# A change to a kernel

A Trainium2 kernel in raw Bass. Each change is traced through the code before it is run; then its result is given, and at the end why.

## The inputs

From the reference program:

~~~python
D_MODEL = 1024
BATCH = 1
SEQ = 1024
DEPTH = 1
DEC_BATCH = 8
DEC_SEQ = 8
PAST_LEN = 1024
PAGE_SIZE = 128
D_MIX = D_MODEL
H_DIFF = 4
QK_HEAD_DIM = D_MIX // 16
V_HEAD_DIM = 2 * QK_HEAD_DIM
DIFF_WIDTH = H_DIFF * V_HEAD_DIM
A_GROUPS = 4
A_WIDTH = D_MIX - DIFF_WIDTH
A_GROUP_DIM = A_WIDTH // A_GROUPS
CHUNK = 128
Q_COLS = H_DIFF * 2 * QK_HEAD_DIM
K_COLS = Q_COLS
V_COLS = DIFF_WIDTH
IN_COLS = Q_COLS + K_COLS + V_COLS + 2 * A_WIDTH
D_FF = 11 * D_MODEL // 4
CONV_W = 3
REL_BUCKETS = 32
REL_MAX_EXACT = REL_BUCKETS // 2
REL_MAX_DIST = 128
Q_BLOCK = 128
NORM_EPS = 1e-6
SUBLN_EPS = 1e-5
NEG_INF = -1e30
kernel_name = "hymba_diffattn_chunkmlp_convffn_step"
_drawn_inputs = setup_inputs
def setup_inputs(seed: int = 0) -> dict:
    key = jax.random.key(seed)
    ks = jax.random.split(key, 32)
    f = jnp.float32
    n_pages = PAST_LEN // PAGE_SIZE
    n_pool = (DEC_BATCH * n_pages * 5) // 4
    def nrm(k, shape, scale=1.0):
        return jax.random.normal(k, shape, f) * scale
    def gain(k, shape):
        return 1.0 + 0.05 * jax.random.normal(k, shape, f)
    page_table = jax.random.permutation(ks[5], n_pool)[:DEC_BATCH * n_pages]
    page_table = page_table.reshape(DEC_BATCH, n_pages).astype(jnp.int32)
    return {
        "x_prompt": nrm(ks[0], (BATCH, SEQ, D_MODEL)),
        "x_sample": nrm(ks[1], (DEC_BATCH, DEC_SEQ, D_MODEL)),
        "cache_k": nrm(ks[2], (DEPTH, n_pool, PAGE_SIZE, H_DIFF, 2 * QK_HEAD_DIM)),
        "cache_v": nrm(ks[3], (DEPTH, n_pool, PAGE_SIZE, H_DIFF, V_HEAD_DIM)),
        "state_conv": nrm(ks[4], (DEPTH, DEC_BATCH, CONV_W - 1, 2 * D_FF)),
        "page_table": page_table,
        "rel_bias": nrm(ks[6], (REL_BUCKETS, H_DIFF), 0.5),
        "norm_mix_pre": gain(ks[7], (DEPTH, D_MODEL)),
        "norm_mix_post": gain(ks[8], (DEPTH, D_MODEL)),
        "norm_ffn_pre": gain(ks[9], (DEPTH, D_MODEL)),
        "norm_ffn_post": gain(ks[10], (DEPTH, D_MODEL)),
        "w_in": nrm(ks[11], (DEPTH, D_MODEL, IN_COLS), D_MODEL ** -0.5),
        "lambda_q1": nrm(ks[12], (DEPTH, QK_HEAD_DIM), 0.1),
        "lambda_k1": nrm(ks[13], (DEPTH, QK_HEAD_DIM), 0.1),
        "lambda_q2": nrm(ks[14], (DEPTH, QK_HEAD_DIM), 0.1),
        "lambda_k2": nrm(ks[15], (DEPTH, QK_HEAD_DIM), 0.1),
        "subln_gain": gain(ks[16], (DEPTH, V_HEAD_DIM)),
        "sgu_ln_gain": gain(ks[17], (DEPTH, A_WIDTH)),
        "sgu_ln_bias": nrm(ks[18], (DEPTH, A_WIDTH), 0.02),
        "w_spatial": nrm(ks[19], (DEPTH, A_GROUPS, CHUNK, CHUNK), CHUNK ** -0.5),
        "b_spatial": 1.0 + nrm(ks[20], (DEPTH, A_GROUPS, CHUNK), 0.02),
        "w_out": nrm(ks[21], (DEPTH, D_MIX, D_MODEL), D_MIX ** -0.5),
        "w_up": nrm(ks[22], (DEPTH, D_MODEL, 2 * D_FF), D_MODEL ** -0.5),
        "conv_w": nrm(ks[23], (DEPTH, CONV_W, 2 * D_FF), CONV_W ** -0.5),
        "conv_b": nrm(ks[24], (DEPTH, 2 * D_FF), 0.02),
        "w_down": nrm(ks[25], (DEPTH, D_FF, D_MODEL), D_FF ** -0.5),
    }
def setup_inputs(seed=0):
    import zlib
    import numpy as np
    out = dict(_drawn_inputs(seed))
    spreads = {}
    factors = {'lambda_q2': 64.0,
     'sgu_ln_bias': 2.993,
     'b_spatial': 15.268,
     'conv_b': 3.468,
     'lambda_q1': 4.275,
     'subln_gain': 5.384}
    for name, (base, spread) in spreads.items():
        noise = np.random.default_rng([zlib.crc32(name.encode()), seed]).standard_normal(out[name].shape)
        drawn = base * np.exp(spread * noise) if base else spread * noise
        out[name] = __import__('jax').numpy.asarray(drawn.astype(out[name].dtype))
    for name, factor in factors.items():
        out[name] = (out[name] * factor).astype(out[name].dtype)
    return out
~~~

## The kernel

This version passes the check below. Parts that the changes do not touch are left out, as marked.

~~~python
import math
from contextlib import ExitStack
import numpy as np
import concourse.bass as bass
from concourse import mybir
ALU = mybir.AluOpType
ACT = mybir.ActivationFunctionType
AX = mybir.AxisListType
F32 = mybir.dt.float32
F32R = mybir.dt.float32r
I32 = mybir.dt.int32
P = 128
D = 1024
KD = D // P
SEQ = 1024
# ... lines 16 to 21 stand in the diff
FF = 2816
JF = FF // P
AW = 512
AG = 4
# ... lines 26 to 30 left out
LINE = 3 * P - 1
def rows(s):
    return P if s < STEPS - 1 else NS
def cols(s):
    return slice(NS + P * s, NS + P * (s + 1)) if s < STEPS - 1 else slice(0, NS)
# ... lines 36 to 69 left out
def _program(ctx, nc, x_prompt, x_sample, cache_k, cache_v, state_conv, page_table, rel_bias,
             norm_mix_pre, norm_mix_post, norm_ffn_pre, norm_ffn_post, w_in,
             lambda_q1, lambda_k1, lambda_q2, lambda_k2, subln_gain, sgu_ln_gain, sgu_ln_bias,
             w_spatial, b_spatial, w_out, w_up, conv_w, conv_b, w_down,
# ... lines 74 to 76 left out
    def at(name, offset, shape, dt=F32):
        return nc.alloc_sbuf_tensor_at(name, shape, dt, offset=BASE + offset)
    class Region:
        def __init__(self, start, end):
            self.at, self.end = start, end
        def put(self, name, shape, dt=F32):
            t = at(name, self.at, shape, dt)
            self.at += (int(np.prod(shape[1:])) * 4 + 31) // 32 * 32
# ... lines 85 to 93 stand in the diff
    gain = keep.put("gain", [P, D])
    sub_gain = keep.put("sub_gain", [P, DV])
    small = keep.put("small", [P, 256])
    neg_half = small[:, 0:1]
    ssq = small[:, 16:32]
    rstd = small[:, 32:48]
# ... lines 100 to 121 left out
    rstd2 = small[:, 190:199]
    mean_sq2 = small[:, 200:209]
# ... lines 124 to 129 stand in the diff
    select_sb = keep.put("select_sb", [P, 66])
    sq_hi, sq_lo, sk_hi, sk_lo = (at(n, 2 * ACT_BYTES + 1024 + 1024 * i, [P, H, NS], F32R)
                                  for i, n in enumerate(("sq_hi", "sq_lo", "sk_hi", "sk_lo")))
    R0 = keep.at
    proj = Region(R0, TOP)
    qT = proj.put("qT", [P, H, NTOK])
    kT = proj.put("kT", [P, H, NTOK])
    R1 = proj.at
    uT = proj.put("uT", [P, AG, NTOK])
    va = proj.put("va", [P, STEPS, AW])
    R2 = proj.at
    GC = 256
# ... lines 142 to 205 left out
    s_sq = at("s_sq", TAIL, [P, H * NS])
    s_rs = at("s_rs", TAIL + 1024, [P, H * NS])
    s_ms = at("s_ms", TAIL + 3072, [P, H * NS])
    s_out = at("s_out", TAIL + 2048, [P, H * NS])
    pages = smp.put("pages", [1, NB * NPAGE], I32)
    prj = Region(R0, TOP)
    wo_raw = prj.put("wo_raw", [P, 2, D])
    wo_hi = prj.put("wo_hi", [P, KD, D], F32R)
    wo_lo = prj.put("wo_lo", [P, KD, D], F32R)
    x_res = prj.put("x_res", [P, 2, D])
    y_nrm = prj.put("y_nrm", [P, 2, D])
    x_mid = prj.put("x_mid", [P, 2, D])
    x2_nrm = prj.put("x2_nrm", [P, 2, D])
# ... lines 219 to 227 stand in the diff
    x_back = at("x_back", W0, [P, 3, D])
    wd_raw = ffn.put("wd_raw", [P, 2, D])
    wd_hi = ffn.put("wd_hi", [P, 2, D], F32R)
    wd_lo = ffn.put("wd_lo", [P, 2, D], F32R)
# ... lines 232 to 246 stand in the diff
    dve_step, pool_step = sem("dve_step"), sem("pool_step")
    steps = {id(dve_step): 0, id(pool_step): 0}
    def own_step(eng, step):
        steps[id(step)] += 1
        eng.wait_ge(step, steps[id(step)])
    x_loaded = [sem(f"x_loaded{i}") for i in range(3)]
    gain_loaded = sem("gain_loaded")
    const_ready = sem("const_ready")
    ssq_ready = sem("ssq_ready")
    rstd_ready = sem("rstd_ready")
# ... lines 257 to 260 left out
    w_loaded = [sem(f"w_loaded{i}") for i in range(2)]
# ... lines 262 to 270 left out
    vn_ready = sem("vn_ready")
    gate_loaded = sem("gate_loaded")
# ... lines 273 to 278 stand in the diff
    ws_hi_ready = sem("ws_hi_ready")
    ws_lo_ready = sem("ws_lo_ready")
# ... lines 281 to 322 left out
    k_out = [k_prompt[0, 0, P * s:P * (s + 1)].rearrange("t h d -> t (h d)") for s in range(STEPS - 1)] + \
            [k_sample[0].rearrange("b t h d -> (b t) (h d)")]
# ... lines 325 to 331 stand in the diff
            jobs += [(kind, g, half, 0, s) for s in range(STEPS)]
        else:
            jobs += [(kind, g, half, f, c) for f in range(2) for c in range(3)]
# ... lines 335 to 349 left out
    QB = SEQ // P
# ... lines 351 to 385 left out
    wo_lo_ready = sem("wo_lo_ready")
# ... lines 387 to 390 left out
    ynrm_ready = sem("ynrm_ready")
    xmid_ready = sem("xmid_ready")
    xmid_stored = [sem(f"xmid_stored{i}") for i in range(2)]
    st_loaded = sem("st_loaded")
    cw_loaded = sem("cw_loaded")
    st_turned = sem("st_turned")
    st_taken = sem("st_taken")
# ... lines 398 to 403 left out
    wu_lo_ready = sem("wu_lo_ready")
    wd_loaded = [sem(f"wd_loaded{i}") for i in range(2)]
    wd_hi_ready = sem("wd_hi_ready")
    wd_lo_ready = sem("wd_lo_ready")
    up_ready = sem("up_ready")
# ... lines 409 to 415 stand in the diff
    g_hi_ready = sem("g_hi_ready")
    g_lo_ready = sem("g_lo_ready")
    down_ready = sem("down_ready")
    ybank_free = sem("ybank_free")
    cs_kept = sem("cs_kept")
    cs_stored = sem("cs_stored")
    fout_ready = sem("fout_ready")
    y_stored = sem("y_stored")
    OUT_BASE = 16 * len(GROUPS)
    UP_BASE = OUT_BASE + 16 * KD // 2
    NIT = JF // 2
    YJ = 2 * STEPS
# ... lines 428 to 433 left out
    def load_smp_bias(eng):
        eng.wait_ge(line_stored, 16)
        eng.wait_ge(sbias_zero, 1)
        for b2 in range(2):
            for h in range(H):
                for m in range(2):
                    r = 64 * b2 + 16 * h + 8 * m
                    base = h * P * LINE + P - 1
# ... lines 442 to 445 left out
    def load_w(sp, p):
        kind, half = GROUPS[p // 2]
        c0 = W_COL[kind] + GC * half
        src = w_in[0, 512 * (p % 2):512 * (p % 2 + 1), c0:c0 + GC].rearrange("(k p) c -> p k c", p=P)
# ... lines 450 to 463 left out
    def _(sp):
# ... lines 465 to 481 left out
        for i, n in enumerate(v_jobs):
            kind, g, half, f, s = jobs[n]
# ... lines 484 to 502 left out
        for b in range(NB):
            for p in range(NPAGE):
# ... lines 505 to 507 left out
                sp.dma_start(kpage[:, p, :], cache_k[0, bass.ds(page, 1)].rearrange("a t h d -> t (a h d)")).then_inc(kp_loaded[p // 4], 16)
            if b >= VR:
                sp.wait_ge(pv_ready, (b - VR) // 2 + 1)
            for p in range(NPAGE):
                page = sp.value_load(pages[0:1, NPAGE * b + p:NPAGE * b + p + 1], min_val=0, max_val=n_pool - 1)
                sp.dma_start(vpage[:, b % VR, p, :], cache_v[0, bass.ds(page, 1)].rearrange("a t h d -> t (a h d)")).then_inc(vp_loaded[b % VR], 16)
        sp.wait_ge(sout_lo_ready, 1)
        sp.dma_start(gain[:], norm_mix_post[0:1, :].to_broadcast([P, D])).then_inc(gain_loaded, 16)
        sp.dma_start(gain2[:], norm_ffn_pre[0:1, :].to_broadcast([P, D])).then_inc(gain_loaded, 16)
        for k in range(KD):
# ... lines 518 to 523 stand in the diff
                    sp.wait_ge(xmid_ready, t - 1)
                sp.dma_start(x_res[0:rows(t), t % 2, :], x_tiles[t]).then_inc(xres_loaded[t % 2], 16)
            if t >= 1:
                sp.wait_ge(xmid_ready, t)
                sp.dma_start(mid_dram[t - 1, 0:rows(t - 1), :], x_mid[0:rows(t - 1), (t - 1) % 2, :]).then_inc(xmid_stored[(t - 1) % 2], 16)
# ... lines 529 to 546 stand in the diff
            for e in range(2):
                if not first:
                    sp.wait_ge(wd_lo_ready, 2 * i + e - 1)
                sp.dma_start(wd_raw[:, e, :], w_down[0, bass.ds(2 * P * i + P * e, P), :]).then_inc(wd_loaded[e], 16)
        iterations(sp, load_ffn)
        sp.wait_ge(up_ready, 4 * NIT)
        for t in range(STEPS + 1):
            if t < STEPS:
                if t >= 3:
                    sp.wait_ge(fout_ready, t - 2)
                sp.dma_start(x_back[0:rows(t), t % 3, :], mid_dram[t, 0:rows(t), :]).then_inc(x_loaded[t % 3], 16)
            if t >= 1:
                sp.wait_ge(fout_ready, t)
                dst = y_prompt[0, P * (t - 1):P * t, :] if t < STEPS else y_sample.rearrange("b t d -> (b t) d")
                sp.dma_start(dst, y_acc[0:rows(t - 1), t - 1, :]).then_inc(y_stored, 16)
        for q in range(6):
            sp.wait_ge(st_taken, 6 + q + 1)
# ... lines 564 to 570 stand in the diff
    @block.scalar
    def _(act):
# ... lines 573 to 580 left out
        for b in range(NB):
            o = slice(DS * b, DS * (b + 1))
            act.dma_start(ws_bd[o, :, o], w_spatial[0, :, 0:DS, 0:DS].rearrange("g t s -> t g s")).then_inc(gate_loaded, 16)
            act.dma_start(bs_smp[:, :, b, :], b_spatial[0:1, :, 0:DS].to_broadcast([P, AG, DS])).then_inc(gate_loaded, 16)
        def xt_hi(s):
            for h in range(2):
                act.wait_ge(xt_ready, 2 * s + h + 1)
                src = PS[:, (2 * s + h) % 8, :].rearrange("p (k t) -> p k t", k=4)[:, :, 0:rows(s)]
# ... lines 589 to 610 left out
        nc.scalar.copy(wsT_hi[:], wsT[:]).then_inc(ws_hi_ready, 1)
        nc.scalar.copy(wbT_hi[:], wbT[:]).then_inc(ws_hi_ready, 1)
        split = 1
        for n, (kind, g, half, f, c) in enumerate(jobs):
# ... lines 615 to 617 left out
            if kind not in ON_ACT:
                continue
            act.wait_ge(job_ready, n + 1)
            if kind == "va":
                nc.scalar.activation(va[0:rows(c), c, GC * half:GC * half + GC], PS[0:rows(c), n % 8, 0:GC],
# ... lines 623 to 630 stand in the diff
                    act.wait_ge(krow_stored[c % 2], 16 * (c // 2))
                nc.scalar.copy(k_rows[0:rows(c), c % 2, :], PS[0:rows(c), n % 8, :]).then_inc(act_took, 1)
                act.wait_ge(act_took, took[n][1])
                act.dma_start(k_out[c], k_rows[0:rows(c), c % 2, :]).then_inc(krow_stored[c % 2], 16)
        def gate_hi(s):
            act.wait_ge(gate_mul, s + 1)
            nc.scalar.copy(act_hi[:, 4:8, cols(s)], g_sum[:, s % 2, :, 0:rows(s)]).then_inc(gate_hi_ready, 1)
        for s in range(STEPS):
# ... lines 639 to 641 left out
            nc.scalar.copy(vn_hi[0:rows(s), s % 2, :], va[0:rows(s), s, :]).then_inc(vn_hi_ready, 1)
# ... lines 643 to 666 left out
        def exponent(i):
            for m in range(2):
# ... lines 669 to 672 left out
                src = PS[:, 2 * m:2 * m + 2, :].rearrange("p a b -> p (a b)")[:, 0:w]
# ... lines 674 to 749 left out
        def x2_hi(t):
            for h in range(2):
                act.wait_ge(xt_ready, 2 * STEPS + 2 * t + h + 1)
                src = PS[:, 4 + (2 * t + h) % 4, :].rearrange("p (k t) -> p k t", k=4)[:, :, 0:rows(t)]
# ... lines 754 to 768 left out
        def ffn_act(i, first, last):
            def split(t, ahead):
                n = 4 * i + t + ahead
                act.wait_ge(w_loaded[(t + ahead) % 2], UP_BASE + 8 * (n - (t + ahead) % 2) + 16)
                if ahead == 2:
                    act.wait_ge(up_ready, 4 * i + t + 1)
                nc.scalar.copy(wu_hi[:, (t + ahead) % 2], wu_raw[:, (t + ahead) % 2]).then_inc(wu_hi_ready, 1)
            if first:
# ... lines 777 to 780 left out
            act.wait_ge(hsp_ready, 2 * i + 2)
            for t in range(4):
# ... lines 783 to 798 stand in the diff
                    act.wait_ge(tap_ready, 4 * i + t + 1)
                    nc.scalar.activation(conv[:, 0, :], conv[:, 0, :], ACT.Silu).then_inc(silu_ready, 1)
                else:
                    act.wait_ge(prod_ready, 2 * i + e + 1)
                    if not first:
                        act.wait_ge(down_ready, YJ * i)
                    nc.scalar.copy(g_hi[:, e, :], conv[:, 1, :]).then_inc(g_hi_ready, 1)
                    if t == 1:
                        for k in range(2):
                            act.wait_ge(wd_loaded[k], 16 * i + 16)
                            nc.scalar.copy(wd_hi[:, k, :], wd_raw[:, k, :]).then_inc(wd_hi_ready, 1)
        iterations(act, ffn_act)
        for t in range(STEPS):
            r = rows(t)
            act.wait_ge(ybank_free, YJ * (NIT - 1) + 2 * t + 4)
            if t >= 1:
                act.wait_ge(ssq_ready, 2 * STEPS + t)
            nc.scalar.activation(conv[0:r, 0, 0:D], y_acc[0:r, t, :], ACT.Square, accum_out=ssq[0:r, t:t + 1]).then_inc(ssq_ready, 1)
    @block.gpsimd
    def _(pool):
        nc.gpsimd.memset(ident[:], 0.0).then_inc(const_ready, 1)
        pool.wait_ge(const_ready, 1)
        nc.gpsimd.affine_select(out=ident[:], in_=ident[:], compare_op=ALU.not_equal, fill=1.0, base=0,
                                pattern=[[-1, P]], channel_multiplier=1).then_inc(const_ready, 1)
# ... lines 823 to 828 stand in the diff
            nc.gpsimd.tensor_scalar(mean_sq[0:n, i:i + 1], src, scale, eps, ALU.mult, ALU.add).then_inc(pool_step, 1)
            own_step(pool, pool_step)
            nc.gpsimd.tensor_tensor(dst, mean_sq[0:n, i:i + 1], neg_half[0:n], ALU.pow).then_inc(done_sem, 1)
        for s in range(STEPS):
            r = rows(s)
            pool.wait_ge(ssq_ready, s + 1)
            root(ssq[0:r, s:s + 1], rstd[0:r, s:s + 1], s, r, 1.0 / D, EPS, rstd_ready)
        for i, w in enumerate((wsT, wbT)):
            pool.wait_ge(ws_taken, i + 1)
            n = P if i == 0 else NS
            nc.gpsimd.affine_select(out=w[:], in_=w[:], compare_op=ALU.is_ge, fill=0.0, base=0,
# ... lines 840 to 873 left out
        nc.gpsimd.memset(y_acc[:], 0.0).then_inc(yacc_zero, 1)
        pool.wait_ge(st_taken, 6)
        pool.wait_ge(cw_taken, 1)
        def ffn_pool(i, first, last):
            if not first:
                pool.wait_ge(tap_ready, 4 * i)
                pool.wait_ge(hs_ready, 4 * i)
                keep_states(i - 1)
            nc.gpsimd.tensor_copy(cwi[:], cw[:, :, :, bass.ds(2 * i, 2)]).then_inc(cwi_ready, 1)
            for half in range(2):
# ... lines 884 to 896 stand in the diff
            c = slice(t, t + 1)
# ... lines 898 to 903 stand in the diff
        dve.wait_ge(setup_loaded, 16 * 7)
        dve.wait_ge(rep_ready, 1)
        for h in range(H):
            nc.vector.tensor_copy(rel_rep[0:BUCKETS, h, :], rel_sb[:, h:h + 1].to_broadcast([BUCKETS, P])).then_inc(rep_ready, 1)
        nc.vector.tensor_tensor(lam_prod[:], lam_in[:, 0:2, :], lam_in[:, 2:4, :], ALU.mult).then_inc(lam_step, 1)
        nc.vector.tensor_scalar(sub_gain[:], sub_gain[:], 1.0 - LAM_INIT, None, ALU.mult).then_inc(lam_step, 1)
        dve.wait_ge(lam_step, 2)
        dve.wait_ge(const_ready, 3)
        nc.vector.tensor_reduce(lam_sum, lam_prod[:], AX.X, ALU.add).then_inc(lam_step, 1)
# ... lines 913 to 915 left out
        dve.wait_ge(gain_loaded, 16)
        def xt_lo(s):
            for h in range(2):
                src = PS[:, (2 * s + h) % 8, :].rearrange("p (k t) -> p k t", k=4)[:, :, 0:rows(s)]
# ... lines 920 to 951 left out
        def center(s):
            r = rows(s)
            dve.wait_ge(ln_rstd_ready, s + 1)
            nc.vector.tensor_scalar(va[0:r, s, :], va[0:r, s, :], ln_mv[0:r, s, 0:1], ln_rstd[0:r, s:s + 1],
                                    ALU.subtract, ALU.mult).then_inc(vc_ready, 1)
        for n, (kind, g, half, f, c) in enumerate(jobs):
# ... lines 958 to 964 left out
                            center(s - 1)
                    center(STEPS - 1)
# ... lines 967 to 975 stand in the diff
                if v_row >= 4:
                    dve.wait_ge(rows_stored[v_row % 4], 16 * (v_row // 4))
# ... lines 978 to 1142 left out
        def x2_lo(t):
            for h in range(2):
                dve.wait_ge(xt_hi_ready, 2 * STEPS + 2 * t + h + 1)
                src = PS[:, 4 + (2 * t + h) % 4, :].rearrange("p (k t) -> p k t", k=4)[:, :, 0:rows(t)]
                dst = cols(t)
                nc.vector.tensor_tensor(act_lo[:, 4 * h:4 * h + 4, dst], src, act_hi[:, 4 * h:4 * h + 4, dst].bitcast(F32),
                                        ALU.subtract).then_inc(xt_lo_ready, 1)
        for t in range(STEPS + 1):
            if t < STEPS:
# ... lines 1152 to 1160 left out
                nc.vector.tensor_tensor(x_mid[0:r, t % 2, :], y_nrm[0:r, t % 2, :], x_res[0:r, t % 2, :], ALU.add).then_inc(xmid_ready, 1)
                dve.wait_ge(rstd_ready, STEPS + t + 1)
                if t >= 2:
                    dve.wait_ge(xt_ready, 2 * STEPS + 2 * (t - 1))
                nc.vector.scalar_tensor_tensor(x2_nrm[0:r, t % 2, :], x_mid[0:r, t % 2, :], rstd3[0:r, t:t + 1], gain2[0:r, :],
                                               ALU.mult, ALU.mult).then_inc(nrm_ready, 1)
            if t >= 1:
                x2_lo(t - 1)
        for q in range(6):
            dve.wait_ge(st_turned, q + 1)
            n = min(8, 2 * JF - 8 * q)
# ... lines 1172 to 1185 stand in the diff
                nc.vector.tensor_tensor(wu_lo[:, q], wu_raw[:, q], wu_hi[:, q].bitcast(F32), ALU.subtract).then_inc(wu_lo_ready, 1)
            if first:
                split(0, 0)
                split(1, 0)
# ... lines 1190 to 1216 stand in the diff
                        for k in range(2):
                            dve.wait_ge(wd_hi_ready, 2 * i + k + 1)
                            nc.vector.tensor_tensor(wd_lo[:, k, :], wd_raw[:, k, :], wd_hi[:, k, :].bitcast(F32), ALU.subtract).then_inc(wd_lo_ready, 1)
        dve.wait_ge(xt_lo_ready, 2 * STEPS + 2 * STEPS)
        for bank in (6, 7):
# ... lines 1222 to 1247 stand in the diff
        for h in range(H):
            pe.wait_ge(rep_ready, h + 2)
            nc.tensor.matmul(PS[:, 4 + h, 0:LINE], rel_rep[:, h, :], lines_sb[:], start=True, stop=True).then_inc(line_ready, 1)
        for s in range(STEPS):
            pe.wait_ge(nrm_ready, s + 1)
            for h in range(2):
# ... lines 1254 to 1258 left out
                for k in range(4):
                    mm = nc.tensor.transpose(PS[:, j % 8, P * k:P * k + rows(s)],
                                             x_nrm[0:rows(s), s % 2, P * (4 * h + k):P * (4 * h + k + 1)],
                                             ident[0:rows(s), 0:rows(s)])
                mm.then_inc(xt_ready, 1)
        pe.wait_ge(gate_loaded, 16 * (4 + 2 * NB))
        pe.wait_ge(xt_lo_ready, 2 * STEPS)
        for i, (w, n) in enumerate(((ws_nat, P), (ws_bd, NS))):
            for g in range(AG):
# ... lines 1268 to 1273 stand in the diff
                group = g
                pe.wait_ge(w_lo_ready, 2 * g + 2)
            if n >= 8:
                pe.wait_ge(*took[n - 8])
            if kind == "krow":
                if c == 0:
                    pe.wait_ge(*last_k_took)
                for h in range(H):
                    mm = nc.tensor.transpose(PS[0:rows(c), n % 8, P * h:P * h + P], kT[:, h, cols(c)], ident[:])
            else:
                if kind in ("va", "v"):
                    out, stat, mov = PS[:, n % 8, 0:GC], wide(c), slice(0, GC)
# ... lines 1286 to 1293 stand in the diff
                    mm = nc.tensor.matmul(out, lhs, rhs, start=(i == 0), stop=(i == len(pairs) - 1))
            mm.then_inc(job_ready, 1)
# ... lines 1296 to 1298 left out
        for s in range(STEPS):
# ... lines 1300 to 1304 left out
            for g in range(AG):
                vs = slice(P * g, P * g + P)
                for i, (a, w) in enumerate(((vn_hi, th), (vn_hi, tl), (vn_lo, th))):
                    mm = nc.tensor.matmul(PS[:, 4 + s % 2, P * g:P * g + r], a[0:r, s % 2, vs], w[:, g, :],
                                          start=(i == 0), stop=(i == 2))
            mm.then_inc(gated, 1)
        def scores(i):
# ... lines 1312 to 1317 left out
            for m in range(2):
# ... lines 1319 to 1322 left out
                for c in range(0, w, 512):
# ... lines 1324 to 1326 left out
                    for j, (a, b) in enumerate(((q_hi, k_hi), (q_hi, k_lo), (q_lo, k_hi))):
                        mm = nc.tensor.matmul(out[:, 0:e - c], a[d, h % 2, qs], b[d, h % 2, c:e],
                                              start=(j == 0), stop=(j == 2 and b0 >= e))
                    if b0 < e:
                        t = slice(b0 - (w - 2 * P), e - (w - 2 * P))
                        for j, b in enumerate((bias_hi, bias_lo)):
                            mm = nc.tensor.matmul(out[:, b0 - c:e - c], identr[:], b[:, h, t], start=False, stop=(j == 1))
# ... lines 1334 to 1431 left out
        def turn_x2(t):
            pe.wait_ge(nrm_ready, STEPS + t + 1)
            for h in range(2):
# ... lines 1435 to 1437 left out
                for k in range(4):
                    mm = nc.tensor.transpose(PS[:, 4 + j % 4, P * k:P * k + rows(t)],
# ... lines 1440 to 1444 left out
        for t in range(STEPS):
# ... lines 1446 to 1449 left out
            for half in range(2):
                parts = [(a, w, k) for k in range(KD) for a, w in ((act_hi, wo_hi), (act_hi, wo_lo), (act_lo, wo_hi))]
                for j, (a, w, k) in enumerate(parts):
                    mm = nc.tensor.matmul(PS[:, 2 * (t % 2) + half, :], a[:, k, wide(t)], w[:, k, 512 * half:512 * half + 512],
# ... lines 1454 to 1460 left out
        for q in range(6):
            n = min(8, 2 * JF - 8 * q)
            if q >= 2:
                pe.wait_ge(st_taken, q - 1)
            nc.tensor.transpose(PS[:, q % 2, 0:16 * n], st_nat[0:16 * n, q, :], ident[0:16 * n, 0:16 * n]).then_inc(st_turned, 1)
        pe.wait_ge(cw_loaded, 16 * 4)
        for w in range(4):
            mm = nc.tensor.transpose(PS[:, 2, 2 * JF * w:2 * JF * (w + 1)], cw_nat[:, w, :], ident[0:2 * JF, 0:2 * JF])
        mm.then_inc(cw_turned, 1)
        pe.wait_ge(st_taken, 6)
        pe.wait_ge(cw_taken, 1)
        def ffn_pe(i, first, last):
            for t in range(4):
                half = t % 2
                if t == 2 and not first:
# ... lines 1476 to 1488 stand in the diff
            pe.wait_ge(g_lo_ready, 2 * i + 2)
            pe.wait_ge(wd_lo_ready, 2 * i + 2)
            for n in range(YJ):
                t, half = n // 2, n % 2
                pe.wait_ge(ybank_free, YJ * i + n + 1)
                parts = [(g, w, e) for e in range(2) for g, w in ((g_hi, wd_hi), (g_hi, wd_lo), (g_lo, wd_hi))]
                for j, (g, w, e) in enumerate(parts):
                    mm = nc.tensor.matmul(PS[:, 6 + half, :], g[:, e, wide(t)], w[:, e, 512 * half:512 * half + 512],
# ... lines 1497 to 1512 stand in the diff
        "w_spatial", "b_spatial", "w_out", "w_up", "conv_w", "conv_b", "w_down"]
_OUTS = [(1, SEQ, D), (NB, DS, D), (1, 1, SEQ, H, 2 * DH), (1, 1, SEQ, H, DV), (1, 1, 2, 2 * FF),
         (1, NB, DS, H, 2 * DH), (1, NB, DS, H, DV), (1, NB, 2, 2 * FF), (1, NB, DS, AW)]
# ... lines 1516 to 1533 left out
~~~

## The check

Each version is built for the chip and then run in the instruction-level simulator with its race detector on. The run must end, and the outputs must be finite and agree with the reference within bounds. A version can fail by a data race, a semaphore race, a deadlock, NaN or inf, wrong values, a read of memory that it has not written, or a refusal by the build. The simulator fills memory that was never written with NaN and refuses most reads of bytes that still belong to an earlier tile. The race detector takes semaphore waits and drains, with what follows from them, as order. Queue order serves between TensorE's matmuls and transposes, except in the row-tile case below; on another engine it does not order a compute instruction's write after an earlier compute instruction's read, whatever the distance. It also counts as data races, when nothing orders them, two engines on one PSUM bank and 32-partition quadrant, reads included; two matmuls from different row tiles of one tiling mode into one bank and quadrant; and two Pool instructions in which different Q7 cores both read or both write the same 16 partitions, the cores being counted from each operand's start partition. A wait on an engine's compute instruction covers its earlier compute instructions. Most reads of SBUF or PSUM bytes last written under another tensor's name are refused, padding included.

## Change 1, to the kernel above

~~~diff
--- before.py
+++ after.py
@@ -16,6 +16,8 @@
 NB, DS = 8, 8
 NS = NB * DS
 NTOK = NS + SEQ
+CW = 364
+NPAD = 3 * CW
 STEPS = SEQ // P + 1
 H, DH, DV = 4, 64, 128
 PAGE, NPAGE = 128, 8
@@ -85,9 +87,9 @@
             assert self.at <= self.end, (name, self.at, self.end)
             return t
     TOP = 212800
-    ACT_BYTES = KD * NTOK * 4
-    act_hi = at("act_hi", 0, [P, KD, NTOK], F32R)
-    act_lo = at("act_lo", ACT_BYTES, [P, KD, NTOK], F32R)
+    ACT_BYTES = KD * NPAD * 4
+    act_hi = at("act_hi", 0, [P, KD, NPAD], F32R)
+    act_lo = at("act_lo", ACT_BYTES, [P, KD, NPAD], F32R)
     keep = Region(2 * ACT_BYTES, 2 * ACT_BYTES + 14000)
     ident = keep.put("ident", [P, P])
     identr = keep.put("identr", [P, P], F32R)
@@ -124,6 +126,7 @@
     ssq3 = small[:, 210:219]
     rstd3 = small[:, 220:229]
     mean_sq3 = small[:, 230:239]
+    SCRATCH = keep.at
     scratch = keep.put("scratch", [P, 512])
     v_smp = keep.put("v_smp", [P, AW])
     smp_bias = keep.put("smp_bias", [P, P + 14 * DS])
@@ -219,9 +222,12 @@
     junk2 = prj.put("junk2", [P, D])
     gain2 = prj.put("gain2", [P, D])
     mid_dram = nc.dram_tensor("mid_dram", [STEPS, P, D], F32)
-    ffn = Region(R0, TOP)
+    ahead = Region(prj.at, TOP)
+    wu_raw = ahead.put("wu_raw", [P, 2, KD, P])
+    st_nat = ahead.put("st_nat", [P, 6, P])
+    cw_nat = ahead.put("cw_nat", [2 * JF, 4, P])
+    ffn = Region(R0, prj.at)
     y_acc = ffn.put("y_acc", [P, STEPS, D])
-    wu_raw = ffn.put("wu_raw", [P, 2, KD, P])
     W0 = ffn.at
     wu_hi = ffn.put("wu_hi", [P, 2, KD, P], F32R)
     wu_lo = ffn.put("wu_lo", [P, 2, KD, P], F32R)
@@ -232,15 +238,13 @@
     conv = ffn.put("conv", [P, 2, NTOK])
     g_hi = ffn.put("g_hi", [P, 2, NTOK], F32R)
     g_lo = ffn.put("g_lo", [P, 2, NTOK], F32R)
-    st_nat = ffn.put("st_nat", [P, 6, P])
     stT = ffn.put("stT", [P, 48, NB, 2])
-    csT = ffn.put("csT", [P, 48, NB, 2])
     cpT = ffn.put("cpT", [P, 2 * JF, 2])
-    cw_nat = ffn.put("cw_nat", [2 * JF, 4, P])
     cw = ffn.put("cw", [P, 4, 2, JF])
     cwi = ffn.put("cwi", [P, 4, 2, 2])
     hsw = ffn.put("hsw", [P, 2, 2, NB, 2 + DS])
     cpw = ffn.put("cpw", [P, 2, 2, 2])
+    h_sb = [ffn.put("h_gate", [P, NPAD]), at("h_up", SCRATCH, [P, NPAD])]
     PS = ctx.enter_context(nc.psum_tensor("PS", [P, 8, 512], F32))
     def sem(name):
         return ctx.enter_context(nc.semaphore(name))
@@ -273,6 +277,7 @@
     krow_stored = [sem(f"krow_stored{i}") for i in range(2)]
     v_kept = sem("v_kept")
     bd_zero = sem("bd_zero")
+    pad_zero = sem("pad_zero")
     ws_turned = sem("ws_turned")
     ws_taken = sem("ws_taken")
     ws_cut = sem("ws_cut")
@@ -325,7 +330,8 @@
     QC, KC, VC, UC, AC = 0, 512, 1024, 1536, 2048
     GROUPS = [("va", 0), ("va", 1), ("u", 0), ("u", 1), ("k", 0), ("k", 1), ("q", 0), ("q", 1), ("v", 0), ("v", 1)]
     W_COL = {"va": AC, "u": UC, "k": KC, "q": QC, "v": VC}
-    CHUNKS = [slice(0, NS), slice(NS, NS + 512), slice(NS + 512, NTOK)]
+    CHUNKS = [slice(CW * c, CW * (c + 1)) for c in range(3)]
+    KEPT = [slice(CW * c, min(CW * (c + 1), NTOK)) for c in range(3)]
     jobs = []
     for g, (kind, half) in enumerate(GROUPS):
         if kind in ("va", "v"):
@@ -409,7 +415,8 @@
     conv_ready = sem("conv_ready")
     tap1_ready = sem("tap1_ready")
     tap_ready = sem("tap_ready")
-    psum_read = sem("psum_read")
+    stap_ready = sem("stap_ready")
+    h_ready = sem("h_ready")
     hs_ready = sem("hs_ready")
     silu_ready = sem("silu_ready")
     prod_ready = sem("prod_ready")
@@ -518,6 +525,15 @@
             if k >= 2:
                 sp.wait_ge(wo_lo_ready, k - 1)
             sp.dma_start(wo_raw[:, k % 2, :], w_out[0, P * k:P * k + P, :]).then_inc(w_loaded[k % 2], 16)
+        for q in range(6):
+            for j in range(8 * q, min(8 * q + 8, 2 * JF)):
+                sp.dma_start(st_nat[16 * (j % 8):16 * (j % 8) + 16, q, :],
+                             state_conv[0].rearrange("b r c -> (b r) c")[:, P * j:P * j + P]).then_inc(st_loaded, 16)
+        for w in range(3):
+            sp.dma_start(cw_nat[:, w, :], conv_w[0, w].rearrange("(j c) -> j c", c=P)).then_inc(cw_loaded, 16)
+        sp.dma_start(cw_nat[:, 3, :], conv_b[0].rearrange("(j c) -> j c", c=P)).then_inc(cw_loaded, 16)
+        for t in range(2):
+            sp.dma_start(wu_raw[:, t], w_up[0, :, FF * t:FF * t + P].rearrange("(k p) c -> p k c", p=P)).then_inc(w_loaded[t], 16)
         for t in range(STEPS + 1):
             if t < STEPS:
                 if t >= 2:
@@ -529,18 +545,10 @@
         sp.wait_ge(xt_lo_ready, 2 * STEPS + 2 * STEPS)
         for i in range(2):
             sp.wait_ge(xmid_stored[i], 16 * ((STEPS + 1 - i) // 2))
-        for q in range(6):
-            for j in range(8 * q, min(8 * q + 8, 2 * JF)):
-                sp.dma_start(st_nat[16 * (j % 8):16 * (j % 8) + 16, q, :],
-                             state_conv[0].rearrange("b r c -> (b r) c")[:, P * j:P * j + P]).then_inc(st_loaded, 16)
-        for w in range(3):
-            sp.dma_start(cw_nat[:, w, :], conv_w[0, w].rearrange("(j c) -> j c", c=P)).then_inc(cw_loaded, 16)
-        sp.dma_start(cw_nat[:, 3, :], conv_b[0].rearrange("(j c) -> j c", c=P)).then_inc(cw_loaded, 16)
         sp.dma_start(gain[:], norm_ffn_post[0:1, :].to_broadcast([P, D])).then_inc(gain_loaded, 16)
         def load_ffn(i, first, last):
-            for t in range(4):
-                if not first or t >= 2:
-                    sp.wait_ge(wu_lo_ready, 4 * i + t - 1)
+            for t in range(2 if first else 0, 4):
+                sp.wait_ge(wu_lo_ready, 4 * i + t - 1)
                 c0 = (t % 2) * FF + P * (t // 2) + 2 * P * i
                 src = w_up[0, :, bass.ds(c0, P)].rearrange("(k p) c -> p k c", p=P)
                 sp.dma_start(wu_raw[:, t % 2], src).then_inc(w_loaded[t % 2], 16)
@@ -564,7 +572,7 @@
             for j in range(8 * q, min(8 * q + 8, 2 * JF)):
                 sp.dma_start(conv_sample[0].rearrange("b r c -> (b r) c")[:, P * j:P * j + P],
                              st_nat[16 * (j % 8):16 * (j % 8) + 16, q, :]).then_inc(cs_stored, 16)
-        sp.wait_ge(st_taken, 6 + 8)
+        sp.wait_ge(st_taken, 6 + 7)
         sp.dma_start(conv_prompt[0, 0].rearrange("r (j c) -> j r c", c=P), cw_nat[:, 0:2, :]).then_inc(cs_stored, 16)
         sp.wait_ge(cs_stored, 16 * (2 * JF + 1))
         sp.wait_ge(y_stored, 16 * STEPS)
@@ -623,8 +631,8 @@
                                      ACT.Gelu_apprx_tanh).then_inc(act_took, 1)
             elif kind == "u":
                 act.wait_ge(line_stored, 16)
-                w = CHUNKS[c].stop - CHUNKS[c].start
-                nc.scalar.activation(uT[:, 2 * half + f, CHUNKS[c]], PS[:, n % 8, 0:w],
+                w = KEPT[c].stop - KEPT[c].start
+                nc.scalar.activation(uT[:, 2 * half + f, KEPT[c]], PS[:, n % 8, 0:w],
                                      ACT.Gelu_apprx_tanh).then_inc(act_took, 1)
             else:
                 if c >= 2:
@@ -783,16 +791,17 @@
                 e, half = t // 2, t % 2
                 act.wait_ge(up_ready, 4 * i + t + 1)
                 if not first or t >= 2:
+                    act.wait_ge(tap_ready, 4 * i + t - 1)
+                h = h_sb[half]
+                nc.scalar.copy(h[:].rearrange("p (c t) -> p c t", c=3), PS[:, 3 * half:3 * half + 3, 0:CW]).then_inc(h_ready, 1)
+                nc.scalar.copy(hsw[:, half, e, :, 2:], PS[:, 3 * half, 0:NS].rearrange("p (b q) -> p b q", b=NB)).then_inc(hs_ready, 1)
+                if not first or t >= 2:
                     act.wait_ge(prod_ready if half == 0 else g_lo_ready, 2 * i + e)
-                if not first or t >= 1:
-                    act.wait_ge(hs_ready, 4 * i + t)
+                act.wait_ge(h_ready, 4 * i + t + 1)
                 if half == 0 and (not first or t >= 2):
                     act.wait_ge(silu_ready, 2 * i + e)
-                src = PS[:, 2 * half:2 * half + 2, :].rearrange("p a b -> p (a b)")
                 tap, bias = cwi[:, 2, half, e:e + 1], cwi[:, 3, half, e:e + 1]
-                nc.scalar.activation(conv[:, half, NS:], src, ACT.Identity, bias=bias, scale=tap).then_inc(conv_ready, 1)
-                nc.scalar.activation(conv[:, half, 0:NS], PS[:, 4 + half, 0:NS], ACT.Identity, bias=bias, scale=tap).then_inc(conv_ready, 1)
-                nc.scalar.copy(hsw[:, half, e, :, 2:], PS[:, 4 + half, 0:NS].rearrange("p (b q) -> p b q", b=NB)).then_inc(hs_ready, 1)
+                nc.scalar.activation(conv[:, half, :], h[:, 0:NTOK], ACT.Identity, bias=bias, scale=tap).then_inc(conv_ready, 1)
                 if not (last and t >= 2):
                     split(t, 2)
                 if half == 0:
@@ -823,6 +832,8 @@
         nc.gpsimd.memset(small[:], -0.5).then_inc(const_ready, 1)
         nc.gpsimd.memset(smp_bias[:], NEG).then_inc(sbias_zero, 1)
         nc.gpsimd.memset(ws_bd[:], 0.0).then_inc(bd_zero, 1)
+        for a in (act_hi, act_lo):
+            nc.gpsimd.memset(a[:, :, NTOK:].bitcast(F32), 0.0).then_inc(pad_zero, 1)
         pool.wait_ge(const_ready, 3)
         nc.gpsimd.tensor_copy(identr[:], ident[:]).then_inc(const_ready, 1)
         def root(src, dst, i, n, scale, eps, done_sem):
@@ -884,13 +895,18 @@
                 nc.gpsimd.tensor_copy(hsw[:, half, :, :, 0:2], stT[:, bass.ds(JF * half + 2 * i, 2)]).then_inc(hsp_ready, 1)
         def keep_states(i):
             for half in range(2):
-                nc.gpsimd.tensor_copy(csT[:, bass.ds(JF * half + 2 * i, 2)], hsw[:, half, :, :, DS:]).then_inc(cs_kept, 1)
+                nc.gpsimd.tensor_copy(stT[:, bass.ds(JF * half + 2 * i, 2)], hsw[:, half, :, :, DS:]).then_inc(cs_kept, 1)
                 nc.gpsimd.tensor_copy(cpT[:, bass.ds(JF * half + 2 * i, 2)], cpw[:, half]).then_inc(cs_kept, 1)
             pool.wait_ge(cs_kept, 4 * i + 4)
         iterations(pool, ffn_pool)
         pool.wait_ge(tap_ready, 4 * NIT)
         pool.wait_ge(hs_ready, 4 * NIT)
         keep_states(NIT - 1)
+        def final_add(t):
+            r = rows(t)
+            pool.wait_ge(ynrm_ready, STEPS + t + 1)
+            pool.wait_ge(x_loaded[t % 3], 16 * (STEPS // 3) + 16 * (t // 3 + 1))
+            nc.gpsimd.tensor_tensor(y_acc[0:r, t, :], y_acc[0:r, t, :], x_back[0:r, t % 3, :], ALU.add).then_inc(fout_ready, 1)
         for t in range(STEPS):
             r = rows(t)
             pool.wait_ge(ssq_ready, 2 * STEPS + t + 1)
@@ -898,6 +914,9 @@
             nc.gpsimd.tensor_scalar(mean_sq[0:r, c], ssq[0:r, c], 1.0 / D, EPS, ALU.mult, ALU.add).then_inc(pool_step, 1)
             own_step(pool, pool_step)
             nc.gpsimd.tensor_tensor(rstd[0:r, c], mean_sq[0:r, c], neg_half[0:r], ALU.pow).then_inc(rstd_ready, 1)
+            if t >= 1:
+                final_add(t - 1)
+        final_add(STEPS - 1)
     @block.vector
     def _(dve):
         nc.vector.memset(rel_rep[:], 1.0).then_inc(rep_ready, 1)
@@ -967,9 +986,9 @@
             if kind in ON_ACT:
                 continue
             dve.wait_ge(job_ready, n + 1)
-            w = CHUNKS[c].stop - CHUNKS[c].start if c < 3 else 0
             if kind in ("q", "k"):
-                dst = (qT if kind == "q" else kT)[:, 2 * half + f, CHUNKS[c]]
+                w = KEPT[c].stop - KEPT[c].start
+                dst = (qT if kind == "q" else kT)[:, 2 * half + f, KEPT[c]]
                 nc.vector.tensor_copy(dst, PS[:, n % 8, 0:w]).then_inc(dve_took, 1)
             else:
                 r = rows(c)
@@ -1172,14 +1191,18 @@
             nc.vector.tensor_copy(stT[:, 8 * q:8 * q + n], PS[:, q % 2, 0:16 * n].rearrange("p (j b r) -> p j b r", b=NB, r=2)).then_inc(st_taken, 1)
         dve.wait_ge(cw_turned, 1)
         nc.vector.tensor_copy(cw[:], PS[:, 2, 0:8 * JF].rearrange("p (w a j) -> p w a j", w=4, a=2)).then_inc(cw_taken, 1)
-        def add_down(base):
-            for n in range(YJ):
-                t, half = n // 2, n % 2
-                r = rows(t)
-                dve.wait_ge(down_ready, base + n + 1)
-                dst = y_acc[0:r, t, 512 * half:512 * half + 512]
-                nc.vector.tensor_tensor(dst, dst, PS[0:r, 6 + half, :], ALU.add).then_inc(ybank_free, 1)
+        def add_down(base, n):
+            t, half = n // 2, n % 2
+            r = rows(t)
+            dve.wait_ge(down_ready, base + n + 1)
+            dst = y_acc[0:r, t, 512 * half:512 * half + 512]
+            nc.vector.tensor_tensor(dst, dst, PS[0:r, 6 + half, :], ALU.add).then_inc(ybank_free, 1)
         def ffn_dve(i, first, last):
+            adds = iter(range(0 if first else YJ))
+            def some_adds(t, most):
+                if t == 1:
+                    for _, n in zip(range(most), adds):
+                        add_down(YJ * i - YJ, n)
             def split(t, ahead):
                 dve.wait_ge(wu_hi_ready, 4 * i + t + ahead + 1)
                 q = (t + ahead) % 2
@@ -1190,27 +1213,31 @@
             for t in range(4):
                 e, half = t // 2, t % 2
                 u = 4 * i + t
-                src = PS[:, 2 * half:2 * half + 2, :].rearrange("p a b -> p (a b)")
+                h = h_sb[half]
                 w1, w0 = cwi[:, 1, half, e:e + 1], cwi[:, 0, half, e:e + 1]
-                dve.wait_ge(conv_ready, 2 * u + 1)
-                nc.vector.scalar_tensor_tensor(conv[:, half, NS + 1:], src[:, 0:SEQ - 1], w1, conv[:, half, NS + 1:],
+                some_adds(t, 1)
+                dve.wait_ge(conv_ready, u + 1)
+                nc.vector.scalar_tensor_tensor(conv[:, half, NS + 1:], h[:, NS:NTOK - 1], w1, conv[:, half, NS + 1:],
                                                ALU.mult, ALU.add).then_inc(tap1_ready, 1)
-                nc.vector.tensor_copy(cpw[:, half, e, :], src[:, SEQ - 2:SEQ]).then_inc(tap1_ready, 1)
+                some_adds(t, 1)
+                nc.vector.tensor_copy(cpw[:, half, e, :], h[:, NTOK - 2:NTOK]).then_inc(tap1_ready, 1)
                 dve.wait_ge(hs_ready, u + 1)
                 smp_c = conv[:, half, 0:NS].rearrange("p (b q) -> p b q", b=NB)
                 nc.vector.scalar_tensor_tensor(smp_c, hsw[:, half, e, :, 1:DS + 1], w1, smp_c, ALU.mult, ALU.add).then_inc(tap1_ready, 1)
                 dve.wait_ge(tap1_ready, 3 * u + 3)
-                nc.vector.scalar_tensor_tensor(conv[:, half, NS + 2:], src[:, 0:SEQ - 2], w0, conv[:, half, NS + 2:],
-                                               ALU.mult, ALU.add).then_inc(psum_read, 1)
-                nc.vector.scalar_tensor_tensor(smp_c, hsw[:, half, e, :, 0:DS], w0, smp_c, ALU.mult, ALU.add).then_inc(tap_ready, 1)
+                nc.vector.scalar_tensor_tensor(smp_c, hsw[:, half, e, :, 0:DS], w0, smp_c, ALU.mult, ALU.add).then_inc(stap_ready, 1)
+                dve.wait_ge(stap_ready, u + 1)
+                nc.vector.scalar_tensor_tensor(conv[:, half, NS + 2:], h[:, NS:NTOK - 2], w0, conv[:, half, NS + 2:],
+                                               ALU.mult, ALU.add).then_inc(tap_ready, 1)
+                some_adds(t, 2)
                 if not (last and t >= 2):
                     split(t, 2)
+                some_adds(t, 2)
                 if half == 1:
                     dve.wait_ge(silu_ready, 2 * i + e + 1)
                     dve.wait_ge(tap_ready, u + 1)
                     nc.vector.tensor_tensor(conv[:, 1, :], conv[:, 0, :], conv[:, 1, :], ALU.mult).then_inc(prod_ready, 1)
-                    if t == 1 and not first:
-                        add_down(YJ * i - YJ)
+                    some_adds(t, YJ)
                     dve.wait_ge(g_hi_ready, 2 * i + e + 1)
                     nc.vector.tensor_tensor(g_lo[:, e, :], conv[:, 1, :], g_hi[:, e, :].bitcast(F32), ALU.subtract).then_inc(g_lo_ready, 1)
                     if t == 1:
@@ -1222,26 +1249,27 @@
             nc.vector.memset(PS[:, bank, :], 0.0).then_inc(ybank_free, 1)
         dve.wait_ge(yacc_zero, 1)
         iterations(dve, ffn_dve)
-        add_down(YJ * (NIT - 1))
-        for q in range(7):
-            dve.wait_ge(st_turned, 6 + q + 1)
+        dve.wait_ge(gain_loaded, 64)
+        def final_norm(t):
+            r = rows(t)
+            dve.wait_ge(rstd_ready, 2 * STEPS + t + 1)
+            nc.vector.scalar_tensor_tensor(y_acc[0:r, t, :], y_acc[0:r, t, :], rstd[0:r, t:t + 1], gain[0:r, :],
+                                           ALU.mult, ALU.mult).then_inc(ynrm_ready, 1)
+        def take_states(q):
+            dve.wait_ge(st_turned, 6 + min(q, 6) + 1)
             if q < 6:
                 n = min(8, 2 * JF - 8 * q)
-                nc.vector.tensor_copy(st_nat[0:16 * n, q, :], PS[0:16 * n, q % 2, 0:P]).then_inc(st_taken, 1)
+                nc.vector.tensor_copy(st_nat[0:16 * n, q, :], PS[0:16 * n, q, 0:P]).then_inc(st_taken, 1)
             else:
-                for r in range(2):
-                    mm = nc.vector.tensor_copy(cw_nat[:, r, :], PS[0:2 * JF, 2, P * r:P * r + P])
-                    mm.then_inc(st_taken, 1)
-        for t in range(STEPS):
-            r = rows(t)
-            dve.wait_ge(rstd_ready, 2 * STEPS + t + 1)
-            if t == 0:
-                dve.wait_ge(gain_loaded, 64)
-            nc.vector.scalar_tensor_tensor(y_acc[0:r, t, :], y_acc[0:r, t, :], rstd[0:r, t:t + 1], gain[0:r, :],
-                                           ALU.mult, ALU.mult).then_inc(dve_step, 1)
-            own_step(dve, dve_step)
-            dve.wait_ge(x_loaded[t % 3], 16 * (STEPS // 3) + 16 * (t // 3 + 1))
-            nc.vector.tensor_tensor(y_acc[0:r, t, :], y_acc[0:r, t, :], x_back[0:r, t % 3, :], ALU.add).then_inc(fout_ready, 1)
+                nc.vector.tensor_copy(cw_nat[:, 0:2, :], PS[0:2 * JF, 0, P:3 * P].rearrange("p (r c) -> p r c", r=2)).then_inc(st_taken, 1)
+        for t in range(STEPS + 2):
+            if t < STEPS:
+                add_down(YJ * (NIT - 1), 2 * t)
+                add_down(YJ * (NIT - 1), 2 * t + 1)
+            if t >= 2:
+                final_norm(t - 2)
+            if 1 <= t < 8:
+                take_states(t - 1)
     @block.tensor
     def _(pe):
         pe.wait_ge(const_ready, 4)
@@ -1268,6 +1296,7 @@
                 mm = nc.tensor.transpose(PS[0:n, 2 + i, n * g:n * g + n], w[:, g, :], ident[0:n, 0:n])
             mm.then_inc(ws_turned, 1)
         pe.wait_ge(ws_taken, 2)
+        pe.wait_ge(pad_zero, 2)
         group = -1
         for n, (kind, g, half, f, c) in enumerate(jobs):
             if g != group and g < len(GROUPS):
@@ -1286,8 +1315,7 @@
                     pairs = [(a[:, k, stat], w[:, g % 2, k, :]) for k in range(KD)
                              for a, w in ((act_hi, w_hi), (act_hi, w_lo), (act_lo, w_hi))]
                 else:
-                    w0 = CHUNKS[c].stop - CHUNKS[c].start
-                    out = PS[:, n % 8, 0:w0]
+                    out = PS[:, n % 8, 0:CW]
                     pairs = [(w[:, g % 2, k, P * f:P * f + P], a[:, k, CHUNKS[c]]) for k in range(KD)
                              for w, a in ((w_hi, act_hi), (w_hi, act_lo), (w_lo, act_hi))]
                 for i, (lhs, rhs) in enumerate(pairs):
@@ -1476,13 +1504,12 @@
                     down_share(i - 1)
                 pe.wait_ge(wu_lo_ready, 4 * i + t + 1)
                 if not first or t >= 2:
-                    pe.wait_ge(psum_read, 4 * i + t - 1)
+                    pe.wait_ge(h_ready, 4 * i + t - 1)
                     pe.wait_ge(hs_ready, 4 * i + t - 1)
-                for c, bank in ((0, 4 + half), (1, 2 * half), (2, 2 * half + 1)):
-                    w = CHUNKS[c].stop - CHUNKS[c].start
+                for c in range(3):
                     parts = [(a, b, k) for k in range(KD) for a, b in ((wu_hi, act_hi), (wu_hi, act_lo), (wu_lo, act_hi))]
                     for j, (a, b, k) in enumerate(parts):
-                        mm = nc.tensor.matmul(PS[:, bank, 0:w], a[:, half, k, :], b[:, k, CHUNKS[c]],
+                        mm = nc.tensor.matmul(PS[:, 3 * half + c, 0:CW], a[:, half, k, :], b[:, k, CHUNKS[c]],
                                               start=(j == 0), stop=(j == len(parts) - 1))
                 mm.then_inc(up_ready, 1)
         def down_share(i):
@@ -1497,16 +1524,14 @@
                                           start=(j == 0), stop=(j == len(parts) - 1))
                 mm.then_inc(down_ready, 1)
         iterations(pe, ffn_pe)
-        down_share(NIT - 1)
         pe.wait_ge(cs_kept, 4 * NIT)
         for q in range(6):
             n = min(8, 2 * JF - 8 * q)
-            if q >= 2:
-                pe.wait_ge(st_taken, 6 + q - 1)
-            nc.tensor.transpose(PS[0:16 * n, q % 2, 0:P], csT[:, 8 * q:8 * q + n].rearrange("p j b r -> p (j b r)"), ident[:]).then_inc(st_turned, 1)
+            nc.tensor.transpose(PS[0:16 * n, q, 0:P], stT[:, 8 * q:8 * q + n].rearrange("p j b r -> p (j b r)"), ident[:]).then_inc(st_turned, 1)
         for r in range(2):
-            mm = nc.tensor.transpose(PS[0:2 * JF, 2, P * r:P * r + P], cpT[:, :, r], ident[:])
+            mm = nc.tensor.transpose(PS[0:2 * JF, 0, P * (r + 1):P * (r + 2)], cpT[:, :, r], ident[:])
         mm.then_inc(st_turned, 1)
+        down_share(NIT - 1)
 _INS = ["x_prompt", "x_sample", "cache_k", "cache_v", "state_conv", "page_table", "rel_bias",
         "norm_mix_pre", "norm_mix_post", "norm_ffn_pre", "norm_ffn_post", "w_in",
         "lambda_q1", "lambda_k1", "lambda_q2", "lambda_k2", "subln_gain", "sgu_ln_gain", "sgu_ln_bias",
~~~

### Trace

1. The diff, hunk by hunk.
   - `CW = 364`, `NPAD = 1092`. `act_hi`/`act_lo` widen to 1092 columns and `keep` shifts. `SCRATCH` is recorded.
   - The new region `ahead` after `prj.at` holds `wu_raw`, `st_nat`, `cw_nat`. `ffn` now ends at `prj.at`, and `csT` is gone.
   - `h_sb` is `h_gate` in `ffn` and `h_up` at `SCRATCH`.
   - Semaphores `pad_zero`, `stap_ready`, `h_ready` arrive and `psum_read` goes. `CHUNKS` becomes even, with `KEPT` for the copies out.
   - SP issues `st_nat`, `cw_nat` and the first two `wu_raw` loads straight after the `wo_raw` loads. The final state wait becomes 6 + 7.
   - ACT copies PSUM banks 3·half to 3·half+2 to `h`, then applies the tap from SBUF. Pool zeroes the pads, keeps states in `stT`, and does the final add.
   - DVE spreads the `add_down` calls, takes its taps from `h`, and reorders the tail. PE uses 364-column matmuls and puts the state transposes in banks 0 to 5, before the last `down_share`.

2. Space. `ACT_BYTES` is 8·1092·4 = 34944, so `keep` spans 69888 to at most 83888. `prj` takes five 8192-byte tensors, two of 32768 and two of 4096, 114688 in all. `ffn` takes 36864 + 5·8192 + 3·8704 + 3072 + 352 + 704 + 64 + 1280 + 32 + 4384 = 113824, which fits under `prj.at`. `ahead` is 8192 + 3072 + 2048 = 13312, so the worst end is 83888 + 114688 + 13312 = 211888, below 212800. `h_up` needs 4368 bytes; `scratch`, `v_smp`, `smp_bias` and `select_sb` give 5344. The other regions are left out.

3. Pads. Do the third-chunk matmuls read unwritten columns 1088 to 1091? `memset(a[:, :, NTOK:].bitcast(F32), 0.0)` writes them under the right names, and `pe.wait_ge(pad_zero, 2)` precedes the jobs. `KEPT` trims the third copy to 360 columns, so `qT`, `kT` and `uT` are not overrun. Whether a left-out alias covers the pads later cannot be seen.

4. PSUM in the up-projection. At u = 4i+t PE writes banks 3·half to 3·half+2, with `down_share` in 6 and 7. At i = 1, t = 0 it waits `h_ready` 3 and `hs_ready` 3, the copies of u = 2, the previous user of half 0. At t = 1 both waits are for 4. In the first iteration `wu_lo_ready` is a DVE signal that follows the `x2_lo` reads and the state copies. It closes.

5. `h_sb` reuse. ACT writes `h` at u after `tap_ready` ≥ u−1, which covers DVE's last read at u−2. DVE had waited `conv_ready` for that u, so ACT's own earlier read is ordered too. The read after the write on ACT is held by `act.wait_ge(h_ready, 4 * i + t + 1)`. DVE counts one `conv_ready` per u, three `tap1_ready` and one `stap_ready`, and each wait matches.

6. `stT` reused for the states. Is Pool's write ordered after its own read of the same columns? It waits `hs_ready` 4i, and ACT issued those copies after `hsp_ready` 2(i−1)+2, which counts the reads. Closed. `cpw` and `hsw` follow the same chain.

7. Spread adds. With i = 1, t = 1 DVE takes 1, 1, 2, 2 and then the remaining 12, 18 in all. PE issues the up share of t = 1 before `down_share(0)`, and ACT needs only that share for `h`. `ybank_free` starts at 2 from the memsets and the third matmul group waits 3, the first add. There is no cycle.

8. Tail. PE transposes q = 0 to 5 into banks 0 to 5, then writes bank 0 columns 128 to 383. Could `take_states(0)` read bank 0 during that? DVE first runs `add_down` for n = 0 to 3, which wait on matmuls issued after all transposes, and the Trainium skill's TensorE page says MATMULs complete in program order. Closed. `st_turned` ends at 13, `st_taken` at 13. `gain_loaded` 64 is four loads. Pool's rstd(t+1) comes after `final_add(t-1)`, whose norm needs only rstd(t−1) and down results, so no cycle appears.

9. The hoisted SP loads. The loop before them is:
   `if k >= 2: sp.wait_ge(wo_lo_ready, k - 1)`
   `sp.dma_start(wo_raw[:, k % 2, :], ...).then_inc(w_loaded[k % 2], 16)`
   At k = 7 SP has waited for `wo_lo_ready` 6, so loads 0 to 5 are consumed. Loads 6 (`w_loaded[0]`) and 7 (`w_loaded[1]`) may still be in flight. The state and tap loads carry no wait. Then comes `sp.dma_start(wu_raw[:, t], ...).then_inc(w_loaded[t], 16)` with no wait either.

10. Can the two loads on one semaphore overlap? `OUT_BASE` is 16·10 = 160 and `UP_BASE` is 160 + 64 = 224. Before load 6, `w_loaded[0]` stands at 208. Load 6 brings it to 224, and the wu load of t = 0 to 240. The consumer of wo load 6 must see 224, since `UP_BASE` counts four wo loads per semaphore; its wait itself is left out. The increments of wo 6 and wu 0 are both outstanding with nothing between them.

11. Does the SP queue order them? The Trainium skill's DMA page says that completion is not FIFO per issuing engine, and that two DMAs in flight sharing a semaphore can satisfy an intermediate wait before the earlier data lands. So 224 can be reached partly or wholly by wu 0, with `wo_raw[:, 0]` unfinished. `w_loaded[1]` has the same fault with wo 7 and wu 1. In the old order SP first waited `xt_lo_ready` 4·STEPS, which lies after the out-projection had used every wo load. Separate destinations do not help; the counter is shared.

12. Other prefetches. `st_loaded` and `cw_loaded` serve only these loads at this point. Whether the high bytes of `ahead` still have earlier users past `sout_lo_ready` rests on left-out lines.

13. Weighing. Space, banks, `h` reuse and the tail close. The unordered increments on `w_loaded[0]` and `w_loaded[1]` follow from printed lines and hold on every schedule in which nothing orders them. The out-projection's intermediate wait meets them first. The forecast is a semaphore race; a data race on `wo_raw` would be its consequence.

Verdict before the run: it fails with a semaphore race (chance of passing: 17 in 100).

### Result

The version failed with a semaphore race.

~~~text
SemaphoreRace: SP (I-2225) increments semaphore 113:w_loaded0 from 224 to 240 and is not ordered after Activation (I-3504)'s wait for it >= 224, which can be met by SP (I-2174) (incremented it to 224) and also by this update: on hardware the wait may pass after either.
~~~

## Trying a fix

Steps 9 to 11 found this fault. SP (I-2225) is the `wu_raw` load of t = 0, taking `w_loaded0` from 224 to 240; SP (I-2174) is `wo_raw` load 6. `w_loaded[1]` has the same slip. Waiting for `UP_BASE` on each semaphore before its `wu_raw` load supplies the order.

~~~diff
--- before.py
+++ after.py
@@ -534,4 +534,5 @@
         sp.dma_start(cw_nat[:, 3, :], conv_b[0].rearrange("(j c) -> j c", c=P)).then_inc(cw_loaded, 16)
         for t in range(2):
+            sp.wait_ge(w_loaded[t], UP_BASE)
             sp.dma_start(wu_raw[:, t], w_up[0, :, FF * t:FF * t + P].rearrange("(k p) c -> p k c", p=P)).then_inc(w_loaded[t], 16)
         for t in range(STEPS + 1):
~~~

Each semaphore reaches `UP_BASE` = 160 + 64 = 224 only when its fourth `wo_raw` load has landed, so the step to 240 follows every increment that the wait for 224 counts. SP waits only for loads it has already issued, so no cycle arises, and no count changes. The risk left is what the first fault hid: left-out aliases of the pads, of the bytes of `ahead`, or of `h_up`. Chance of passing: 72 in 100.

The patched version passed the check.

The pass confirms the cure: each `wu_raw` increment now follows the four `wo_raw` increments counted before it on that semaphore. It was not run on a chip. The prefetch stays hoisted. Each of the first two `wu_raw` loads can no longer overlap the last `wo_raw` load on its own semaphore, and SP's later loads queue behind the waits too.

## Why change 1 failed

An increment that a wait did not count is safe when it is ordered after that wait, or after the increments that the wait counted. The hoisted loads had neither. Before the change, `sp.wait_ge(xt_lo_ready, 2 * STEPS + 2 * STEPS)` stood in front of them.

A chip can be harmed: the Trainium skill's DMA page reports stale reads on trn2 from two in-flight DMAs sharing a semaphore. Here part of `wo_raw[:, 0]` could still hold load 4.

The trace in hindsight. The forecast was right, and steps 9 to 11 decided it. Step 10 rested on a left-out consumer wait, inferred from `UP_BASE`; the message confirms it as Activation's. Step 12 left open who used the bytes of `ahead` earlier, and step 3 whether an alias covers the pads. The patched version keeps both placements and passes, so the simulator raises no objection to either. Step 11 also named the same pattern on `w_loaded[1]`, which the patch covers.

To carry over. When a DMA prefetch is hoisted past a wait, check every counter it increments, not only its destination. Each increment must be ordered after the consumer's wait that did not count it, or after the increments that this wait counted; a semaphore that no other load in flight shares also avoids the fault.
